# A change to a kernel

A Trainium2 kernel in raw Bass. Each change is traced through the code before it is run; then its result is given, and at the end why.

## The inputs

From the reference program:

~~~python
D_MODEL = 1024
BATCH = 1
SEQ = 512
DEPTH = 1
DEC_BATCH = 8
DEC_SEQ = 4
PAST_LEN = 2048
PAGE_SIZE = 128
HEAD_DIM = 64
EPS = 1e-6
ROPE_THETA = 10000.0
SSM_WIDTH = 512
SSM_GROUP = 16
SSM_GROUPS = SSM_WIDTH // SSM_GROUP
SSM_STATE = 64
DT_MIN = 1e-3
DT_MAX = 1e-1
SWA_Q_HEADS = 4
SWA_KV_HEADS = 2
SWA_REP = SWA_Q_HEADS // SWA_KV_HEADS
SWA_WIDTH = SWA_Q_HEADS * HEAD_DIM
SWA_KV_WIDTH = SWA_KV_HEADS * HEAD_DIM
WINDOW = 128
MEM_TOKENS = 256
MEM_HEADS = 4
MEM_WIDTH = MEM_HEADS * HEAD_DIM
MIX_WIDTH = SSM_WIDTH + SWA_WIDTH + MEM_WIDTH
IN_WIDTH = SSM_WIDTH + SWA_WIDTH + 2 * SWA_KV_WIDTH + MEM_WIDTH
SPLITS = (SSM_WIDTH, SSM_WIDTH + SWA_WIDTH, SSM_WIDTH + SWA_WIDTH + SWA_KV_WIDTH,
          SSM_WIDTH + SWA_WIDTH + 2 * SWA_KV_WIDTH)
PEER_HEADS = 8
PEER_KEYS = 128
PEER_EXPERTS = PEER_KEYS * PEER_KEYS
PEER_TOPK = 16
PEER_QDIM = 256
PEER_HALF = PEER_QDIM // 2
PEER_CHUNK = 256
kernel_name = 'hymba_s5_swa_sink_memx_peer_step'
~~~

The reference program's inputs, by name, type and shape:

~~~text
x_prompt: float32 [1, 512, 1024]
x_sample: float32 [8, 4, 1024]
state_ssm_re: float32 [1, 8, 32, 64]
state_ssm_im: float32 [1, 8, 32, 64]
cache_win_k: float32 [1, 8, 128, 2, 64]
cache_win_v: float32 [1, 8, 128, 2, 64]
cache_mem_k: float32 [1, 8, 256, 4, 64]
cache_mem_v: float32 [1, 8, 256, 4, 64]
mem_prompt: float32 [1, 256, 1024]
norm1_g: float32 [1, 1024]
w_in: float32 [1, 1024, 1280]
ssm_log_dt: float32 [1, 32, 64]
ssm_a_re: float32 [1, 32, 64]
ssm_a_im: float32 [1, 32, 64]
ssm_b_re: float32 [1, 32, 64, 16]
ssm_b_im: float32 [1, 32, 64, 16]
ssm_c_re: float32 [1, 32, 16, 64]
ssm_c_im: float32 [1, 32, 16, 64]
ssm_d: float32 [1, 32, 16]
w_glu: float32 [1, 512, 512]
b_glu: float32 [1, 512]
swa_q_norm: float32 [1, 64]
swa_k_norm: float32 [1, 64]
swa_sinks: float32 [1, 4]
mem_norm_g: float32 [1, 1024]
w_mem_kv: float32 [1, 1024, 512]
mem_q_norm: float32 [1, 64]
mem_k_norm: float32 [1, 64]
w_out: float32 [1, 1024, 1024]
norm2_g: float32 [1, 1024]
peer_wq: float32 [1, 1024, 2048]
peer_k1: float32 [1, 128, 128]
peer_k2: float32 [1, 128, 128]
peer_u: float32 [1, 16384, 1024]
peer_v: float32 [1, 16384, 1024]
~~~

## The kernel

This version passes the check below. Parts that the changes do not touch are left out, as marked.

~~~python
from contextlib import ExitStack
import numpy as np
import concourse.bass as bass
from concourse import mybir
from concourse.alu_op_type import AluOpType as ALU
ACT = mybir.ActivationFunctionType
AX = mybir.AxisListType
F32 = mybir.dt.float32
BF16 = mybir.dt.bfloat16
U32 = mybir.dt.uint32
P = 128
D = 1024
KD = D // P
SEQ, NSEQ, DSEQ = 512, 8, 4
NSMP = NSEQ * DSEQ
T = SEQ + NSMP
NT = 5
ROWS = [P, P, P, P, NSMP]
HD = 64
# ... lines 20 to 22 left out
G, N, C = 32, 64, 16
GP = G // 2
CH = 8
NJ = SEQ // CH
COLS = NJ + NSEQ
# ... lines 28 to 30 left out
PH, PK, TOPK = 8, 128, 16
CAND = 80
BIG = 3.0e38
SLOTS = PH * TOPK
class Chain:
    def __init__(self, eng, sem):
        self.eng, self.sem, self.n = eng, sem, 0
    def __call__(self, ins):
        self.n += 1
        ins.then_inc(self.sem, 1)
        self.eng.wait_ge(self.sem, self.n)
def widen(ap, axis, n):
    v = ap.unsqueeze(axis)
    shape = list(v.shape)
    shape[axis] = n
    return v.broadcast_to(shape)
class Stage:
    def __init__(self, nc, name, side="left"):
        self.nc, self.name, self.side, self.ctx = nc, name, side, ExitStack()
    def __enter__(self):
        self.ctx.__enter__()
        return self
    def __exit__(self, *a):
        return self.ctx.__exit__(*a)
    def sb(self, name, shape, dt=F32):
        return self.ctx.enter_context(self.nc.sbuf_tensor(f"sb_{self.name}_{name}", shape, dt, side=self.side))
    def ps(self, name, shape, dt=F32):
        return self.ctx.enter_context(self.nc.psum_tensor(f"sb_{self.name}_{name}", shape, dt))
    def sem(self, name):
        return self.ctx.enter_context(self.nc.semaphore(f"sb_{self.name}_{name}"))
    def block(self):
        return self.nc.Block()
# ... lines 63 to 94 left out
        s_mm = S.sem("projected")
        s_z = S.sem("evacuated")
        s_u = [S.sem(f"u_stored{i}") for i in range(2)]
# ... lines 98 to 102 left out
        s_out = S.sem("stored")
        s_v = S.sem("dve_chain")
        s_init = S.sem("init")
        rows = ROWS + [P, P]
# ... lines 107 to 138 left out
            def _(pool):
                pool.dma_start(K.x[:, 0:4, :], d["x_tok"][0:SEQ, :].rearrange("(i p) n -> p i n", p=P)).then_inc(s_xtok, 16)
                pool.dma_start(K.x[0:NSMP, 4, :], d["x_tok"][SEQ:T, :]).then_inc(s_xtok, 16)
                pool.dma_start(mem_tok[:, :, :], d["mem_tok"]).then_inc(s_xtok, 16)
                pool.dma_start(K.ident[:, :], d["ident"]).then_inc(s_xtok, 16)
# ... lines 144 to 259 left out
def attend(nc, d, K):
    with Stage(nc, "att") as S:
# ... lines 262 to 276 left out
        es = S.sb("es", [P, 2, 4])
        sc = S.ps("sc", [P, 2048])
        tp = S.ps("tp", [P, 1024])
        ov = S.ps("ov", [P, 2, 512])
        s_in = S.sem("masks_landed")
        s_cache = S.sem("caches_landed")
        s_sc = S.sem("scores")
        s_sm = S.sem("scores_read")
        s_mx = S.sem("maxima")
        s_ex = S.sem("exps")
        s_pr = S.sem("probs")
        s_tp = S.sem("probs_turned")
        s_te = S.sem("turned_out")
        s_ov = S.sem("values")
        s_oe = S.sem("values_out")
        s_v = S.sem("dve_chain")
# ... lines 293 to 307 left out
        with S.block() as block:
            @block.sync
            def _(sp):
                sp.dma_start(mask[:, :], d["mask"]).then_inc(s_in, 16)
                sp.dma_start(sinks[:, :], d["sinks"]).then_inc(s_in, 16)
                sp.dma_start(smask[:, :], d["smask"]).then_inc(s_in, 16)
                sp.dma_start(bmask[:, :], d["bmask"]).then_inc(s_in, 16)
                sp.dma_start(kcT[:, :, :], d["kcT"]).then_inc(s_cache, 16)
                sp.dma_start(vc[:, :, :], d["vc"]).then_inc(s_cache, 16)
                sp.dma_start(mcT[:, :, :, :], d["mcT"]).then_inc(s_cache, 16)
                sp.dma_start(mcv[:, :, :, :], d["mcv"]).then_inc(s_cache, 16)
# ... lines 319 to 350 left out
                def turn(n):
                    kind, i = units[n]
                    h, w, lo = shape(kind, i)
                    pe.wait_ge(s_pr, n + 1)
                    if n >= 1:
                        pe.wait_ge(s_te, n)
                    if h == 4:
                        for x in range(4):
                            for m in range(lo // 128, 2):
                                mm = pe.transpose(tp[:, (2 * x + m) * P:(2 * x + m + 1) * P],
                                                  pr[:, n % 2, x * 256 + m * P:x * 256 + (m + 1) * P], K.ident[:, :])
                    else:
                        pe.transpose(tp[:, 0:P], pr[:, n % 2, 0:P], K.ident[:, :])
                        mm = pe.transpose(tp[0:w - P, P:2 * P], pr[:, n % 2, P:w], K.ident[:, :])
                    mm.then_inc(s_tp, 1)
# ... lines 366 to 412 left out
            def _(dve):
                step = Chain(dve, s_v)
                dve.wait_ge(s_in, 64)
                SCALE = float(HD) ** -0.5
                def maxima(n):
# ... lines 418 to 427 left out
                    elif kind == "mem":
                        ins = dve.tensor_scalar(sm[:, n % 2, :], sc[:, at:at + 1024], SCALE, None, ALU.mult)
                    elif kind == "swin":
                        W = NSEQ * WIN
                        ins = dve.scalar_tensor_tensor(big[:, 0:W + NSMP], sc[:, 0:W + NSMP], SCALE, smask[:, :], ALU.mult, ALU.add)
                    else:
                        ins = dve.scalar_tensor_tensor(big[:, :].rearrange("p (b k) -> p b k", b=NSEQ),
# ... lines 435 to 438 left out
                    if h == 1:
                        k = WIN if kind == "swin" else MEM
                        ins = dve.tensor_reduce(sm[:, n % 2, 0:k], big[:, 0:NSEQ * k].rearrange("p (b k) -> p k b", b=NSEQ), AX.X, ALU.max)
                        if kind == "swin":
                            ins = dve.tensor_copy(sm[:, n % 2, k:k + NSMP], big[:, NSEQ * k:NSEQ * k + NSMP])
# ... lines 444 to 465 left out
            def _(act):
                def exps(n):
                    kind, i = units[n]
                    h, w, lo = shape(kind, i)
                    act.wait_ge(s_mx, n + 1)
                    if n >= 2:
                        act.wait_ge(s_tp, n - 1)
                    src, dst = probs(sm, kind, i, n), probs(pr, kind, i, n)
                    if kind in ("win", "swin"):
                        act.activation(es[:, n % 2, 0:h], es[:, n % 2, 0:h], ACT.Exp)
                    for x in range(h):
                        ins = act.activation(dst[:, x, :], src[:, x, :], ACT.Exp, bias=nm[:, n % 2, x:x + 1],
                                             accum_out=den[:, n % 2, x:x + 1])
                    ins.then_inc(s_ex, 1)
                def evacuate(n):
# ... lines 481 to 485 left out
                    if h == 4:
                        v = lambda t: t.rearrange("p (h m q) -> p h m q", h=4, m=2)[:, :, lo // 128:, :]
                        ins = act.activation(v(prT[:, n % 2, :]), v(tp[:, :]), ACT.Copy)
                    elif kind == "swin":
                        act.activation(prT[:, n % 2, 0:P], tp[:, 0:P], ACT.Copy)
                        ins = act.activation(prT[0:NSMP, n % 2, P:2 * P], tp[0:NSMP, P:2 * P], ACT.Copy)
                    else:
                        ins = act.activation(prT[:, n % 2, 0:2 * P], tp[:, 0:2 * P], ACT.Copy)
# ... lines 494 to 509 left out
def ssm(nc, d, K):
    with Stage(nc, "ssm") as S:
# ... lines 512 to 516 left out
        L = S.sb("L", [P, 3, CH + 1, GP])
# ... lines 518 to 521 left out
        W = S.sb("W", [P, 2, GP, CH, C])
# ... lines 523 to 527 left out
        U = S.sb("U", [P, G, NJ + 2 * NSEQ])
        V = tmp[:, :, :, :, :].rearrange("p a g t c -> p (a g t c)")[:, 0:2 * GP * (NJ + 2 * NSEQ)]\
# ... lines 530 to 543 left out
        s_in = S.sem("params_landed")
# ... lines 545 to 548 left out
        s_v = S.sem("dve_chain")
# ... lines 550 to 556 left out
        s_wt = S.sem("w_turned")
# ... lines 558 to 568 left out
        s_out = S.sem("stored")
# ... lines 570 to 575 left out
        with S.block() as block:
            @block.sync
            def _(sp):
                sp.dma_start(par[:, :, :], d["ssm_par"]).then_inc(s_in, 16)
                sp.dma_start(bc[:, :, :, :], d["ssm_bc"]).then_inc(s_in, 16)
                sp.dma_start(dsk[:, :], d["ssm_d"]).then_inc(s_in, 16)
                sp.dma_start(s0[:, :, :, :], d["ssm_s0"]).then_inc(s_in, 16)
                us = d["u_scratch"]
                sp.dma_start(uch[0:NJ, :, :], us[0:SEQ, :].rearrange("(j t) c -> j t c", t=CH)).then_inc(s_uch, 16)
                sp.wait_ge(s_uz, 1)
                smp = us[SEQ:T, :].rearrange("(b t) c -> b t c", t=DSEQ)
                sp.dma_start(uch[NJ:NJ + NSEQ, 0:DSEQ, :], smp).then_inc(s_uch, 16)
                sp.dma_start(uch[NJ + NSEQ:NC, DSEQ:CH, :], smp).then_inc(s_uch, 16)
                sp.wait_ge(s_z, 1)
                for t in range(CH):
                    o = (CH - 1 - t) * C
                    sp.dma_start(MT[t * C:(t + 1) * C, :, :], ZK[:, :, o:o + P]).then_inc(s_mt, 16)
                sp.wait_ge(s_scan, 1)
                sp.dma_start(d["p_ssm"], fin[:, :, :]).then_inc(s_out, 16)
                sp.wait_ge(s_sf, 1)
                sp.dma_start(d["s_ssm"], sfin[:, :, :, :]).then_inc(s_out, 16)
                sp.wait_ge(s_out, 32)
            @block.scalar
            def _(act):
                act.wait_ge(s_in, 64)
                act.activation(w[:, 0, :], par[:, 0, :], ACT.Exp).then_inc(s_a, 1)
                act.wait_ge(s_b, 1)
                act.activation(w[:, 3, :], w[:, 1, :], ACT.Exp).then_inc(s_a, 1)
# ... lines 604 to 606 left out
                act.activation(ug.rearrange("p g (t c) -> p g t c", c=C), uch[:, :, :].rearrange("p t (g c) -> p g t c", c=C),
                               ACT.Copy).then_inc(s_ug, 1)
                for n, gs in enumerate(ub):
                    act.wait_ge(s_ut, n + 1)
                    k = len(gs)
                    act.activation(U[:, gs[0]:gs[0] + k, :], pp[:, n, 0:k * NC].rearrange("p (g j) -> p g j", j=NC),
                                   ACT.Copy).then_inc(s_ue, 1)
                for n in range(8):
                    act.wait_ge(s_wt, n + 1)
                    act.activation(WT[:, n // 4, (n % 4) * 4:(n % 4) * 4 + 4, :],
                                   pp[:, n, :].rearrange("p (g j) -> p g j", j=P), ACT.Copy).then_inc(s_we, 1)
                for n in range(8):
                    act.wait_ge(s_kt, n + 1)
                    act.activation(ZK[:, :, (CH - 1) * C:].rearrange("p (a m e) x -> p a e m x", m=4, e=2)[:, n // 2, n % 2, :, :], pp[0:C, n, :].rearrange("p (g j) -> p g j", j=P),
                                   ACT.Copy).then_inc(s_ke, 1)
                for n, gs in enumerate(vb):
                    act.wait_ge(s_vm, n + 1)
                    k = len(gs)
                    act.activation(V[:, :, gs[0]:gs[0] + k, :].rearrange("p r g j -> p g r j"),
                                   pp[:, n, 0:k * 2 * NC].rearrange("p (g r j) -> p g r j", r=2, j=NC),
                                   ACT.Copy).then_inc(s_ve, 1)
                for n in range(8):
                    act.wait_ge(s_ym, n + 1)
                    act.activation(K.y[0:COLS, :, :].rearrange("p t (a m e c) -> p a e m t c", m=4, e=2, c=C)[:, n // 2, n % 2, :, :, :],
                                   pp[0:COLS, n, :].rearrange("p (g t c) -> p g t c", t=CH, c=C), ACT.Gelu).then_inc(s_ye, 1)
            @block.vector
            def _(dve):
# ... lines 634 to 638 left out
                dve.wait_ge(s_in, 64)
# ... lines 640 to 643 left out
                for n, quarter in enumerate((0.0, 0.25)):
# ... lines 645 to 654 left out
                    ins = dve.tensor_scalar(r, r, 3.1415925, -3.1415925, ALU.min, ALU.max)
                    if n:
                        ins.then_inc(s_b, 1)
# ... lines 658 to 697 left out
                for t in range(CH):
                    ins = dve.tensor_copy(Lrev[:, :, t, :], L[:, 0:2, CH - 1 - t, :])
# ... lines 700 to 726 left out
                tt(k0, k0, dI[:, :, :], ALU.add).then_inc(s_z, 1)
# ... lines 728 to 735 left out
                tt(sfin[:, :, :, :], sfin[:, :, :, :], v, ALU.add).then_inc(s_sf, 1)
            @block.gpsimd
            def _(pool):
                n = 0
                pool.memset(uch[NJ:NC, :, :], 0.0).then_inc(s_uz, 1)
                pool.wait_ge(s_in, 64)
                pool.wait_ge(s_wt, 8)
# ... lines 743 to 747 left out
                for j in range(NJ):
                    pool.wait_ge(s_g, n)
                    pool.tensor_tensor(prod[:, :, :, :], A8[:, :, :, :], widen(SPv[:, :, :, j], 1, 2), ALU.mult).then_inc(s_g, 1)
                    n += 1
                    pool.wait_ge(s_g, n)
                    pool.tensor_tensor(part[:, :, :], prod[:, :, 0, :], prod[:, :, 1, :], ALU.add).then_inc(s_g, 1)
                    n += 1
                    pool.wait_ge(s_g, n)
                    dst = SPv[:, :, :, j + 1] if j + 1 < NJ else fin[:, :, :]
                    pool.tensor_tensor(dst, part[:, :, :], V[:, :, :, j], ALU.add).then_inc(s_g, 1)
# ... lines 758 to 761 left out
            def _(pe):
# ... lines 763 to 768 left out
                for n in range(8):
# ... lines 770 to 774 left out
                    mm.then_inc(s_wt, 1)
# ... lines 776 to 808 left out
def mix(nc, d, K):
    with Stage(nc, "mix", "right") as S:
# ... lines 811 to 819 left out
        pq = S.ps("pq", [P, 4, 512])
        s_in = S.sem("glu_landed")
# ... lines 822 to 824 left out
        s_gm = S.sem("glu_summed")
        s_sg = S.sem("sigmoids")
        s_gl = S.sem("glu_done")
        s_om = S.sem("out_summed")
        s_h = S.sem("residual")
# ... lines 830 to 837 stand in the diff
            def _(sp):
                sp.dma_start(wg[:, :, :], d["w_glu"]).then_inc(s_in, 16)
# ... lines 840 to 845 stand in the diff
                    kc, th = n // 2, n % 2
                    if n >= 4:
                        pe.wait_ge(s_ye, n - 3)
                    for t in range(4):
                        mm = pe.transpose(pq[:, n % 4, t * COLS:(t + 1) * COLS],
                                          K.y[0:COLS, th * 4 + t, kc * P:(kc + 1) * P], K.ident[:COLS, :COLS])
                    mm.then_inc(s_yt, 1)
                pe.wait_ge(s_in, 48)
                pe.wait_ge(s_ye, 8)
                for n in range(8):
                    co, th = n // 2, n % 2
                    if n >= 4:
                        pe.wait_ge(s_sg, n - 3)
                    for kc in range(4):
                        mm = pe.matmul(pq[:, n % 4, 0:4 * COLS], wg[:, kc, co * P:(co + 1) * P],
                                       yT[:, kc, th * 4:(th + 1) * 4, :], start=(kc == 0), stop=(kc == 3))
# ... lines 862 to 876 stand in the diff
                        pe.wait_ge(s_h, i - 1)
                    for k in range(KD):
                        for c in range(2):
# ... lines 880 to 888 stand in the diff
                    kc, th = n // 2, n % 2
                    act.wait_ge(s_yt, n + 1)
                    act.activation(yT[:, kc, th * 4:(th + 1) * 4, :], pq[:, n % 4, 0:4 * COLS].rearrange("p (t j) -> p t j", j=COLS),
                                   ACT.Copy).then_inc(s_ye, 1)
                act.wait_ge(s_in, 48)
                for n in range(8):
                    co = n // 2
                    act.wait_ge(s_gm, n + 1)
                    if n >= 2:
# ... lines 898 to 918 stand in the diff
                for n in range(8):
                    co, th = n // 2, n % 2
                    dve.wait_ge(s_sg, n + 1)
                    prompt = K.mixedT[:, co, 0:SEQ].rearrange("p (j t) -> p t j", t=CH)[:, th * 4:(th + 1) * 4, :]
                    ins = dve.tensor_tensor(prompt, yT[:, co, th * 4:(th + 1) * 4, 0:NJ], sg[:, n % 2, :, 0:NJ], ALU.mult)
                    if th == 0:
                        smp = K.mixedT[:, co, SEQ:T].rearrange("p (b t) -> p t b", t=DSEQ)
                        ins = dve.tensor_tensor(smp, yT[:, co, 0:DSEQ, NJ:COLS], sg[:, n % 2, :, NJ:COLS], ALU.mult)
                    ins.then_inc(s_gl, 1)
                for i in range(NT):
                    r = ROWS[i]
                    dve.wait_ge(s_om, i + 1)
                    dve.tensor_tensor(K.x[:r, i, :], K.x[:r, i, :], pp[:r, i % 2, :, :].rearrange("p a b -> p (a b)"),
                                      ALU.add).then_inc(s_h, 1)
                    dve.wait_ge(s_std, i + 1)
# ... lines 934 to 947 stand in the diff
        left = S.sb("left", [P, 4, PK])
        cand = S.sb("cand", [P, PH, CAND])
        cleft = S.sb("cleft", [P, 4, CAND])
# ... lines 951 to 1043 stand in the diff
                    tt(cand[:r, :, 16:72].rearrange("p h (a b) -> p h a b", b=8), widen(v1[:, :, 1:8], 3, 8),
                       widen(v2[:, :, 0:8], 2, 7), ALU.add)
                    tt(cand[:r, :, 72:80], v1[:, :, 8:16], v2[:, :, 0:1].broadcast_to([r, PH, 8]), ALU.add)
                    step(dve.tensor_copy(idxb[:r, :, :], idx[:r, :, :]))
                    p8 = pos[:r, :].rearrange("p (h k) -> p h k", k=TOPK)
                    for b in range(2):
                        hs = range(b * 4, b * 4 + 4)
                        for h in hs:
                            ins = dve.max(top[:r, h, 0:8], cand[:r, h, :])
                        step(ins)
                        for h in hs:
                            dve.max_index(p8[:, h, 0:8], top[:r, h, 0:8], cand[:r, h, :])
                            ins = dve.match_replace(cleft[:r, h % 4, :], top[:r, h, 0:8], cand[:r, h, :], -BIG)
                        step(ins)
                        for h in hs:
                            ins = dve.max(top[:r, h, 8:16], cleft[:r, h % 4, :])
                        step(ins)
# ... lines 1061 to 1068 stand in the diff
                    step(dve.tensor_copy(F[1], t32[:r, :]))
                    step(ts(F[1], F[1], -8.0, 0.0, ALU.add, ALU.max))
                    step(dve.scalar_tensor_tensor(F[1], F[0], -64.0, F[1], ALU.add, ALU.max))
                    ts(F[2], F[1], 1.0, 8.0, ALU.min, ALU.mult)
                    step(dve.scalar_tensor_tensor(F[3], F[1], -8.0, F[0], ALU.mult, ALU.add))
                    step(tt(F[3], F[3], F[2], ALU.subtract))
                    dve.tensor_copy(rcb[:r, 0, :], F[1])
                    step(ts(rcb[:r, 1, :], F[3], 0.0, None, ALU.max))
# ... lines 1077 to 1217 stand in the diff
def build(nc, d):
    K = Kept()
    with Stage(nc, "kept") as S:
        K.x = S.sb("x", [P, NT, D])
        K.ident = S.sb("ident", [P, P])
        K.eps = S.sb("eps", [P, 1])
        with Stage(nc, "mixing", "right") as M:
# ... lines 1225 to 1229 left out
                K.mv = H.sb("mv", [P, 2, 256])
                project(nc, d, K)
                attend(nc, d, K)
            K.y = M.sb("y", [NJ + 2 * NSEQ, CH, UW])
            ssm(nc, d, K)
# ... lines 1235 to 1245 stand in the diff
    inv = (10000.0 ** (-np.arange(half, dtype=np.float32) / half)).astype(np.float32)
    pos = np.concatenate([np.arange(SEQ), np.tile(2048 + np.arange(DSEQ), NSEQ)]).astype(np.float32)
    ang = pos[:, None] * inv[None, :]
    rope = np.zeros((P, NT, 2, HD), np.float32)
    for i in range(NT):
# ... lines 1251 to 1261 left out
    return {
# ... lines 1263 to 1266 left out
        "iota": np.tile(np.arange(TOPK, dtype=np.float32), (P, 1)),
        "ident": np.eye(P, dtype=np.float32),
        "ident4": np.tile(np.eye(NSMP, dtype=np.float32), (4, 1)),
# ... lines 1270 to 1331 left out
def returned(r):
    ps, ss = r["p_ssm"], r["s_ssm"]
# ... lines 1334 to 1349 left out
~~~

## The check

Each version is built for the chip and then run in the instruction-level simulator with its race detector on. The run must end, and the outputs must be finite and agree with the reference within bounds. A version can fail by a data race, a semaphore race, a deadlock, NaN or inf, wrong values, a read of memory that it has not written, or a refusal by the build. The simulator fills memory that was never written with NaN and refuses most reads of bytes that still belong to an earlier tile.

## Change 1, to the kernel above

~~~diff
--- before.py
+++ after.py
@@ -830,8 +830,6 @@
         s_ss = S.sem("squares")
         s_std = S.sem("std")
         s_xn = S.sem("normed")
-        s_xt = S.sem("normed_turned")
-        s_xe = S.sem("normed_out")
         s_v = S.sem("dve_chain")
         with S.block() as block:
             @block.sync
@@ -840,6 +838,7 @@
                 sp.dma_start(bg[:, :], d["b_glu"]).then_inc(s_in, 16)
                 sp.dma_start(g2[:, :], d["g2"]).then_inc(s_in, 16)
                 sp.dma_start(wo[:, :, :], d["w_out"]).then_inc(s_wo, 16)
+                sp.dma_start(K.wq[:, :, :], d["wq"]).then_inc(K.s_wq, 16)
             @block.tensor
             def _(pe):
                 for n in range(8):
@@ -862,15 +861,6 @@
                     mm.then_inc(s_gm, 1)
                 pe.wait_ge(s_wo, 16)
                 pe.wait_ge(s_gl, 8)
-                def turn(i):
-                    r = ROWS[i]
-                    pe.wait_ge(s_xn, i + 1)
-                    if i >= 2:
-                        pe.wait_ge(s_xe, i - 1)
-                    for k in range(KD):
-                        mm = pe.transpose(pq[:, (i % 2) * 2 + k // 4, (k % 4) * P:(k % 4) * P + r],
-                                          K.xn[:r, i, k * P:(k + 1) * P], K.ident[:r, :r])
-                    mm.then_inc(s_xt, 1)
                 for i in range(NT):
                     r = ROWS[i]
                     if i >= 2:
@@ -880,9 +870,6 @@
                             mm = pe.matmul(pp[:r, i % 2, c, :], K.mixedT[:, k, i * P:i * P + r], wo[:, k, c * 512:(c + 1) * 512],
                                            start=(k == 0), stop=(k == KD - 1))
                     mm.then_inc(s_om, 1)
-                    if i >= 1:
-                        turn(i - 1)
-                turn(NT - 1)
             @block.scalar
             def _(act):
                 for n in range(8):
@@ -898,21 +885,12 @@
                         act.wait_ge(s_gl, n - 1)
                     act.activation(sg[:, n % 2, :, :], pq[:, n % 4, 0:4 * COLS].rearrange("p (t j) -> p t j", j=COLS),
                                    ACT.Sigmoid, bias=bg[:, co:co + 1]).then_inc(s_sg, 1)
-                def out(i):
-                    r = ROWS[i]
-                    act.wait_ge(s_xt, i + 1)
-                    act.activation(K.xnT[:, :, i * P:i * P + r],
-                                   pq[:, (i % 2) * 2:(i % 2) * 2 + 2, :].rearrange("p a (b t) -> p (a b) t", t=P)[:, :, :r],
-                                   ACT.Copy).then_inc(s_xe, 1)
                 for i in range(NT):
                     r = ROWS[i]
                     act.wait_ge(s_h, i + 1)
                     act.activation(square[:r, :], K.x[:r, i, :], ACT.Square, accum_out=ss[:r, i:i + 1]).then_inc(s_ss, 1)
                     act.wait_ge(s_ss, i + 1)
                     act.activation(ss[:r, i:i + 1], ss[:r, i:i + 1], ACT.Sqrt, bias=K.eps[:r, 0:1], scale=1.0 / D).then_inc(s_std, 1)
-                    if i >= 1:
-                        out(i - 1)
-                out(NT - 1)
             @block.vector
             def _(dve):
                 step = Chain(dve, s_v)
@@ -934,14 +912,31 @@
                     step(dve.reciprocal(ss[:r, i:i + 1], ss[:r, i:i + 1]))
                     dve.scalar_tensor_tensor(K.xn[:r, i, :], K.x[:r, i, :], ss[:r, i:i + 1], g2[:r, :], ALU.mult,
                                              ALU.mult).then_inc(s_xn, 1)
-def route(nc, d, K):
-    with Stage(nc, "route") as S:
-        wq = S.sb("wq", [P, KD, PH * 256])
+def experts(nc, d, K):
+    with Stage(nc, "peer") as S:
+        RU, RV, RD = 7, 8, 4
+        GRP = TOPK
+        order = [4, 0, 1, 2, 3]
+        count = [SLOTS // 4 if i == 4 else SLOTS for i in order]
+        first = [sum(count[:k]) for k in range(NT + 1)]
+        steps = [(k, s) for k in range(NT) for s in range(count[k])]
+        NS, NG = len(steps), len(steps) // GRP
+        NH2 = 2 * PH
+        U = S.sb("U", [P, RU, D])
+        V = S.sb("V", [P, RV, D])
+        dg = S.sb("dg", [P, RD, P])
+        a = S.sb("a", [P, 2, GRP])
+        ga = S.sb("ga", [P, 2, GRP])
+        wt = S.sb("wt", [P, 2, GRP])
+        ident4 = S.sb("ident4", [P, NSMP])
+        xs = S.sb("xs", [P, D])
+        es = S.sb("es", [P, SLOTS // 4], U32)
+        gs = S.sb("gs", [P, SLOTS // 4])
         keys = S.sb("keys", [P, 2, PK])
-        qT = S.sb("qT", [P, 2 * PH, T])
+        xnT = S.sb("xnT", [P, KD, P])
+        qT = S.sb("qT", [P, NH2, P])
         iota = S.sb("iota", [P, TOPK], BF16)
         iotaf = S.sb("iotaf", [P, TOPK])
-        NH2 = 2 * PH
         val = S.sb("val", [P, NH2, TOPK])
         idx = S.sb("idx", [P, NH2, TOPK], U32)
         idxb = S.sb("idxb", [P, NH2, TOPK], BF16)
@@ -951,93 +946,109 @@
         top = S.sb("top", [P, PH, TOPK])
         pos = S.sb("pos", [P, SLOTS], U32)
         t32 = S.sb("t32", [P, SLOTS], U32)
-        f = S.sb("f", [P, 5, SLOTS])
+        f = S.sb("f", [P, 4, SLOTS])
         rcb = S.sb("rcb", [P, 2, SLOTS], BF16)
         hot = S.sb("hot", [P, SLOTS, TOPK], BF16)
-        pick = S.sb("pick", [P, SLOTS, TOPK], BF16)
         ex = S.sb("ex", [P, PH, TOPK])
         dn = S.sb("dn", [P, PH])
+        acc = S.ps("acc", [P, 2, 512])
         pq = S.ps("pq", [P, 2, 512])
-        pqs = S.ps("pqs", [P, 2, 512])
         psc = S.ps("psc", [P, 4, 512])
-        s_wq = [S.sem(f"wq{k}_landed") for k in range(4)]
         s_keys = S.sem("keys_landed")
+        s_xs = S.sem("sample_rows_spread")
+        s_es = S.sem("sample_experts_spread")
+        s_gs = S.sem("sample_gates_spread")
+        s_xt = S.sem("rows_turned")
+        s_xe = S.sem("rows_out")
         s_qm = S.sem("queries_summed")
         s_qe = S.sem("queries_out")
         s_sc = S.sem("scores")
         s_sr = S.sem("scores_read")
-        s_e = S.sem("exps")
-        s_d = S.sem("differences")
-        s_v = S.sem("dve_chain")
+        s_df = S.sem("differences")
+        s_ex = S.sem("exps")
+        s_id = S.sem("experts_known")
+        s_gt = S.sem("gates_known")
+        s_u = [S.sem(f"u_landed{n}") for n in range(RU)]
+        s_v = [S.sem(f"v_landed{n}") for n in range(RV)]
+        s_dot = S.sem("dots")
+        s_ga = S.sem("gelus")
+        s_wt = S.sem("weights")
+        s_dg = S.sem("diagonals")
+        s_mm = S.sem("summed")
+        s_y = S.sem("result")
+        s_out = S.sem("stored")
+        s_ch = S.sem("dve_chain")
+        TURN, QUERY, SCORE = 0, (8, 14, 20, 26), (30, 32, 34, 36)
+        TURN_OUT, QUERY_OUT, EXPS = 2, (11, 17, 23, 29), 96
+        BEST, SUMS, NUMBERS, GATES, RESULT = (56, 62, 68, 74), 82, 92, 8, 15
         with S.block() as block:
             @block.sync
             def _(sp):
                 sp.dma_start(keys[:, :, :], d["keys"]).then_inc(s_keys, 16)
                 sp.dma_start(iotaf[:, :], d["iota"]).then_inc(s_keys, 16)
-                for q in range(4):
-                    sp.dma_start(wq[:, :, q * 512:(q + 1) * 512], d["wq"][:, :, q * 512:(q + 1) * 512]).then_inc(s_wq[q], 16)
-            @block.tensor
-            def _(pe):
-                for m in range(NH2):
-                    if m % 4 == 0:
-                        pe.wait_ge(s_wq[m // 4], 16)
-                    if m >= 2:
-                        pe.wait_ge(s_qe, m - 1)
-                    for k in range(KD):
-                        pe.matmul(pq[:, m % 2, :], wq[:, k, m * P:(m + 1) * P], K.xnT[:, k, 0:SEQ], start=(k == 0), stop=(k == KD - 1))
-                        mm = pe.matmul(pqs[:, m % 2, 0:NSMP], wq[:, k, m * P:(m + 1) * P], K.xnT[:, k, SEQ:T],
-                                       start=(k == 0), stop=(k == KD - 1))
-                    mm.then_inc(s_qm, 1)
-                pe.wait_ge(s_keys, 32)
-                pe.wait_ge(s_qe, NH2)
-                for i in range(NT):
-                    r = ROWS[i]
-                    for b in range(4):
-                        n = i * 4 + b
-                        if n >= 4:
-                            pe.wait_ge(s_sr, n - 3)
-                        for m in range(4):
-                            hh = b * 4 + m
-                            mm = pe.matmul(psc[:r, b, m * P:(m + 1) * P], qT[:, hh, i * P:i * P + r], keys[:, hh % 2, :],
-                                           start=True, stop=True)
-                        mm.then_inc(s_sc, 1)
-            @block.scalar
-            def _(act):
-                for m in range(NH2):
-                    act.wait_ge(s_qm, m + 1)
-                    act.activation(qT[:, m, 0:SEQ], pq[:, m % 2, :], ACT.Copy)
-                    act.activation(qT[:, m, SEQ:T], pqs[:, m % 2, 0:NSMP], ACT.Copy).then_inc(s_qe, 1)
-                for i in range(NT):
-                    r = ROWS[i]
-                    act.wait_ge(s_d, i + 1)
-                    act.activation(ex[:r, :, :], ex[:r, :, :], ACT.Exp).then_inc(s_e, 1)
+                sp.dma_start(ident4[:, :], d["ident4"]).then_inc(s_keys, 16)
+                spread = [(slice(q * NSMP, (q + 1) * NSMP), slice(q * SLOTS // 4, (q + 1) * SLOTS // 4)) for q in range(4)]
+                for t, c in spread:
+                    sp.dma_start(xs[t, :], K.xn[0:NSMP, 4, :]).then_inc(s_xs, 16)
+                sp.wait_ge(s_id, 1)
+                for t, c in spread:
+                    sp.dma_start(es[t, :], K.expert[0:NSMP, 4, c]).then_inc(s_es, 16)
+                sp.wait_ge(s_gt, 1)
+                for t, c in spread:
+                    sp.dma_start(gs[t, :], K.gate[0:NSMP, 4, c]).then_inc(s_gs, 16)
+                for k, i in enumerate(order):
+                    sp.wait_ge(s_y, k + 1)
+                    dst = d["y_s"] if i == 4 else d["y_p"][i * P:(i + 1) * P, :]
+                    sp.dma_start(dst, K.x[:ROWS[i], i, :]).then_inc(s_out, 16)
+                sp.wait_ge(s_out, 16 * NT)
+            @block.gpsimd
+            def _(pool):
+                LAG = GRP // 2
+                def rows(n):
+                    k, s = steps[n]
+                    return K.expert[:, order[k], s:s + 1] if k else es[:, s:s + 1]
+                pool.wait_ge(s_es, 64)
+                for n in range(NS + LAG):
+                    if n < NS:
+                        k, s = steps[n]
+                        if k and s == 0:
+                            pool.wait_ge(s_id, k + 1)
+                        if n >= RU:
+                            pool.wait_ge(s_dot, n - RU + 1)
+                        pool.indirect_dma_start(U[:, n % RU, :], None, d["peer_u"],
+                                                bass.IndirectOffsetOnAxis(ap=rows(n), axis=0)).then_inc(s_u[n % RU], 16)
+                    m = n - LAG
+                    if m >= 0:
+                        if m >= RV:
+                            pool.wait_ge(s_mm, m - RV + 1)
+                        pool.indirect_dma_start(V[:, m % RV, :], None, d["peer_v"],
+                                                bass.IndirectOffsetOnAxis(ap=rows(m), axis=0)).then_inc(s_v[m % RV], 16)
             @block.vector
             def _(dve):
-                step = Chain(dve, s_v)
+                step = Chain(dve, s_ch)
                 tt, ts = dve.tensor_tensor, dve.tensor_scalar
-                dve.wait_ge(s_keys, 32)
-                step(dve.tensor_copy(iota[:, :], iotaf[:, :]))
-                for i in range(NT):
-                    r = ROWS[i]
-                    for b in range(4):
-                        n = i * 4 + b
-                        dve.wait_ge(s_sc, n + 1)
-                        hh = [b * 4 + m for m in range(4)]
-                        sc = [psc[:r, b, m * P:(m + 1) * P] for m in range(4)]
-                        for m in range(4):
-                            ins = dve.max(val[:r, hh[m], 0:8], sc[m])
-                        step(ins)
-                        for m in range(4):
-                            dve.max_index(idx[:r, hh[m], 0:8], val[:r, hh[m], 0:8], sc[m])
-                            ins = dve.match_replace(left[:r, m, :], val[:r, hh[m], 0:8], sc[m], -BIG)
-                        ins.then_inc(s_sr, 1)
-                        dve.wait_ge(s_sr, n + 1)
-                        for m in range(4):
-                            ins = dve.max(val[:r, hh[m], 8:16], left[:r, m, :])
-                        step(ins)
-                        for m in range(4):
-                            ins = dve.max_index(idx[:r, hh[m], 8:16], val[:r, hh[m], 8:16], left[:r, m, :])
-                        step(ins)
+                def best(k, b):
+                    r = ROWS[order[k]]
+                    n = 4 * k + b
+                    dve.wait_ge(s_sc, n + 1)
+                    hh = [b * 4 + m for m in range(4)]
+                    sc = [psc[:r, b, m * P:(m + 1) * P] for m in range(4)]
+                    for m in range(4):
+                        ins = dve.max(val[:r, hh[m], 0:8], sc[m])
+                    step(ins)
+                    for m in range(4):
+                        dve.max_index(idx[:r, hh[m], 0:8], val[:r, hh[m], 0:8], sc[m])
+                        ins = dve.match_replace(left[:r, m, :], val[:r, hh[m], 0:8], sc[m], -BIG)
+                    ins.then_inc(s_sr, 1)
+                    dve.wait_ge(s_sr, n + 1)
+                    for m in range(4):
+                        ins = dve.max(val[:r, hh[m], 8:16], left[:r, m, :])
+                    step(ins)
+                    for m in range(4):
+                        ins = dve.max_index(idx[:r, hh[m], 8:16], val[:r, hh[m], 8:16], left[:r, m, :])
+                    step(ins)
+                def sums(k):
+                    r = ROWS[order[k]]
                     v = val[:r, :, :].rearrange("p (h e) k -> p h e k", e=2)
                     v1, v2 = v[:, :, 0, :], v[:, :, 1, :]
                     tt(cand[:r, :, 0:16], v2, v1[:, :, 0:1].broadcast_to([r, PH, 16]), ALU.add)
@@ -1061,8 +1072,11 @@
                         for h in hs:
                             ins = dve.max_index(p8[:, h, 8:16], top[:r, h, 8:16], cleft[:r, h % 4, :])
                         step(ins)
-                    tt(ex[:r, :, :], top[:r, :, :], top[:r, :, 0:1].broadcast_to([r, PH, TOPK]), ALU.subtract).then_inc(s_d, 1)
-                    F = [f[:r, n, :] for n in range(5)]
+                    tt(ex[:r, :, :], top[:r, :, :], top[:r, :, 0:1].broadcast_to([r, PH, TOPK]), ALU.subtract).then_inc(s_df, 1)
+                def numbers(k):
+                    i = order[k]
+                    r = ROWS[i]
+                    F = [f[:r, n, :] for n in range(4)]
                     dve.tensor_copy(F[0], pos[:r, :])
                     step(ts(t32[:r, :], pos[:r, :], 56.0, None, ALU.add))
                     step(ts(t32[:r, :], t32[:r, :], 3, None, ALU.logical_shift_right))
@@ -1077,141 +1091,165 @@
                     ib = idxb[:r, :, :].rearrange("p (h e) k -> p h e k", e=2)
                     for e in range(2):
                         step(tt(hot[:r, :, :], widen(rcb[:r, e, :], 2, TOPK), widen(iota[:r, :], 1, SLOTS), ALU.is_equal))
-                        step(tt(pick[:r, :, :].rearrange("p (h k) j -> p h k j", k=TOPK),
-                                hot[:r, :, :].rearrange("p (h k) j -> p h k j", k=TOPK),
-                                widen(ib[:, :, e, :], 2, TOPK), ALU.mult))
-                        step(dve.tensor_reduce(F[e], pick[:r, :, :], AX.X, ALU.add))
-                    dve.scalar_tensor_tensor(K.expert[:r, i, :], F[0], float(PK), F[1], ALU.mult, ALU.add)
-                    dve.wait_ge(s_e, i + 1)
+                        h4 = hot[:r, :, :].rearrange("p (h k) j -> p h k j", k=TOPK)
+                        step(tt(h4, h4, widen(ib[:, :, e, :], 2, TOPK), ALU.mult))
+                        step(dve.tensor_reduce(F[e], hot[:r, :, :], AX.X, ALU.add))
+                    dve.scalar_tensor_tensor(K.expert[:r, i, :], F[0], float(PK), F[1], ALU.mult, ALU.add).then_inc(s_id, 1)
+                def gates(k):
+                    i = order[k]
+                    r = ROWS[i]
+                    dve.wait_ge(s_ex, k + 1)
                     step(dve.tensor_reduce(dn[:r, :], ex[:r, :, :], AX.X, ALU.add))
                     step(dve.reciprocal(dn[:r, :], dn[:r, :]))
-                    step(tt(K.gate[:r, i, :].rearrange("p (h k) -> p h k", k=TOPK), ex[:r, :, :], widen(dn[:r, :], 2, TOPK), ALU.mult))
-def experts(nc, d, K):
-    with Stage(nc, "peer") as S:
-        RU, RV = 8, 16
-        GRP = TOPK
-        steps = [(i, s) for i in range(4) for s in range(SLOTS)] + [(4, s) for s in range(SLOTS // 4)]
-        NS = len(steps)
-        NG = NS // GRP
-        U = S.sb("U", [P, RU, D])
-        V = S.sb("V", [P, RV, D])
-        dg = S.sb("dg", [P, 4, P])
-        a = S.sb("a", [P, 2, GRP])
-        ga = S.sb("ga", [P, 2, GRP])
-        wt = S.sb("wt", [P, 2, GRP])
-        ident4 = S.sb("ident4", [P, NSMP])
-        xs = S.sb("xs", [P, D])
-        es = S.sb("es", [P, SLOTS // 4], U32)
-        gs = S.sb("gs", [P, SLOTS // 4])
-        junk = S.sb("junk", [P, 2, D])
-        acc = S.ps("acc", [P, 2, 2, 512])
-        s_in = S.sem("sample_spread")
-        s_u = [S.sem(f"u_landed{n}") for n in range(RU)]
-        s_vv = [S.sem(f"v_landed{n}") for n in range(RV)]
-        s_dot = S.sem("dots")
-        s_ga = S.sem("gelus")
-        s_wt = S.sem("weights")
-        s_dg = S.sem("diagonals")
-        s_mm = S.sem("summed")
-        s_y = S.sem("result")
-        s_out = S.sem("stored")
-        def group(n):
-            return steps[n][0]
-        with S.block() as block:
-            @block.sync
-            def _(sp):
-                sp.dma_start(ident4[:, :], d["ident4"]).then_inc(s_in, 16)
-                for q in range(4):
-                    t = slice(q * NSMP, (q + 1) * NSMP)
-                    c = slice(q * (SLOTS // 4), (q + 1) * (SLOTS // 4))
-                    sp.dma_start(xs[t, :], K.xn[0:NSMP, 4, :]).then_inc(s_in, 16)
-                    sp.dma_start(es[t, :], K.expert[0:NSMP, 4, c]).then_inc(s_in, 16)
-                    sp.dma_start(gs[t, :], K.gate[0:NSMP, 4, c]).then_inc(s_in, 16)
-                for i in range(4):
-                    sp.wait_ge(s_y, i + 1)
-                    sp.dma_start(d["y_p"][i * P:(i + 1) * P, :], K.x[:, i, :]).then_inc(s_out, 16)
-                sp.wait_ge(s_y, 5)
-                sp.dma_start(d["y_s"], K.x[0:NSMP, 4, :]).then_inc(s_out, 16)
-                sp.wait_ge(s_out, 80)
-            @block.gpsimd
-            def _(pool):
-                LAG = GRP // 2
-                def rows(n):
-                    i, s = steps[n]
-                    return K.expert[:, i, s:s + 1] if i < 4 else es[:, s:s + 1]
-                pool.wait_ge(s_in, 16 * 13)
-                for n in range(NS + LAG):
-                    if n < NS:
-                        if n >= RU:
-                            pool.wait_ge(s_dot, n - RU + 1)
-                        pool.indirect_dma_start(U[:, n % RU, :], None, d["peer_u"],
-                                                bass.IndirectOffsetOnAxis(ap=rows(n), axis=0)).then_inc(s_u[n % RU], 16)
-                    m = n - LAG
-                    if m >= 0:
-                        if m >= RV:
-                            pool.wait_ge(s_mm, m - RV + 1)
-                        pool.indirect_dma_start(V[:, m % RV, :], None, d["peer_v"],
-                                                bass.IndirectOffsetOnAxis(ap=rows(m), axis=0)).then_inc(s_vv[m % RV], 16)
-            @block.vector
-            def _(dve):
-                dve.wait_ge(s_in, 16 * 13)
+                    tt(K.gate[:r, i, :].rearrange("p (h k) -> p h k", k=TOPK), ex[:r, :, :], widen(dn[:r, :], 2, TOPK),
+                       ALU.mult).then_inc(s_gt, 1)
                 def weights(g):
-                    i, s = steps[g * GRP]
-                    gate = K.gate[:, i, s:s + GRP] if i < 4 else gs[:, s:s + GRP]
+                    k, s = steps[g * GRP]
+                    if s == 0:
+                        if k:
+                            dve.wait_ge(s_gt, k + 1)
+                        else:
+                            dve.wait_ge(s_gs, 64)
+                    gate = K.gate[:, order[k], s:s + GRP] if k else gs[:, s:s + GRP]
                     dve.wait_ge(s_ga, g + 1)
                     if g >= 2:
                         dve.wait_ge(s_dg, GRP * (g - 1))
-                    dve.tensor_tensor(wt[:, g % 2, :], ga[:, g % 2, :], gate, ALU.mult).then_inc(s_wt, 1)
-                def result(i):
+                    tt(wt[:, g % 2, :], ga[:, g % 2, :], gate, ALU.mult).then_inc(s_wt, 1)
+                def result(k):
+                    i = order[k]
                     r = ROWS[i]
-                    dve.wait_ge(s_mm, min((i + 1) * SLOTS, NS))
-                    dve.tensor_tensor(K.x[:r, i, :], K.x[:r, i, :], acc[:r, i % 2, :, :].rearrange("p a b -> p (a b)"),
-                                      ALU.add).then_inc(s_y, 1)
+                    dve.wait_ge(s_mm, first[k + 1])
+                    tt(K.x[:r, i, :], K.x[:r, i, :], acc[:r, :, :].rearrange("p a b -> p (a b)"), ALU.add).then_inc(s_y, 1)
+                dve.wait_ge(s_keys, 48)
+                step(dve.tensor_copy(iota[:, :], iotaf[:, :]))
+                for b in range(4):
+                    best(0, b)
+                sums(0)
+                numbers(0)
+                gates(0)
+                dve.wait_ge(s_xs, 64)
                 for n in range(NS):
-                    i, s = steps[n]
+                    k, s = steps[n]
                     g = n // GRP
                     if n % GRP == 0 and g >= 2:
                         dve.wait_ge(s_ga, g - 1)
                     if n % GRP == 1 and g >= 1:
                         weights(g - 1)
-                    if i >= 1 and s == 2 * GRP - 1:
-                        result(i - 1)
+                    if k and s == GATES:
+                        gates(k)
+                    if k and s == RESULT:
+                        result(k - 1)
+                    if k + 1 < NT:
+                        at = (2, 6, 10, 14) if k == 0 else BEST
+                        if s in at:
+                            best(k + 1, at.index(s))
+                        if s == (20 if k == 0 else SUMS):
+                            sums(k + 1)
+                        if s == (24 if k == 0 else NUMBERS):
+                            numbers(k + 1)
                     dve.wait_ge(s_u[n % RU], 16 * (n // RU + 1))
-                    if n >= 2:
-                        dve.wait_ge(s_dot, n - 1)
-                    x = K.xn[:, i, :] if i < 4 else xs[:, :]
-                    dve.tensor_tensor_reduce(junk[:, n % 2, :], U[:, n % RU, :], x, 1.0, 0.0, ALU.mult, ALU.add,
+                    x = K.xn[:, order[k], :] if k else xs[:, :]
+                    dve.tensor_tensor_reduce(U[:, n % RU, :], U[:, n % RU, :], x, 1.0, 0.0, ALU.mult, ALU.add,
                                              a[:, g % 2, n % GRP:n % GRP + 1]).then_inc(s_dot, 1)
                 weights(NG - 1)
-                result(4)
+                result(NT - 1)
             @block.scalar
             def _(act):
-                for g in range(NG):
-                    act.wait_ge(s_dot, GRP * (g + 1))
-                    if g >= 2:
-                        act.wait_ge(s_wt, g - 1)
-                    act.activation(ga[:, g % 2, :], a[:, g % 2, :], ACT.Gelu).then_inc(s_ga, 1)
-                    act.wait_ge(s_wt, g + 1)
-                    for k in range(GRP):
-                        n = g * GRP + k
-                        if n >= 4:
-                            act.wait_ge(s_mm, n - 3)
-                        i = steps[n][0]
-                        dst, src = (dg[:, n % 4, :], K.ident[:, :]) if i < 4 else (dg[:, n % 4, 0:NSMP], ident4[:, :])
-                        act.activation(dst, src, ACT.Copy, scale=wt[:, g % 2, k:k + 1]).then_inc(s_dg, 1)
+                def turned_out(k):
+                    r = ROWS[order[k]]
+                    act.wait_ge(s_xt, k + 1)
+                    act.activation(xnT[:, :, 0:r], pq[:, :, :].rearrange("p a (b t) -> p (a b) t", t=P)[:, :, 0:r],
+                                   ACT.Copy).then_inc(s_xe, 1)
+                def queries_out(k, b):
+                    r = ROWS[order[k]]
+                    act.wait_ge(s_qm, 4 * k + b + 1)
+                    act.activation(qT[:, 4 * b:4 * b + 4, 0:r], pq[:, b % 2, :].rearrange("p (m t) -> p m t", t=P)[:, :, 0:r],
+                                   ACT.Copy).then_inc(s_qe, 1)
+                def exps(k):
+                    r = ROWS[order[k]]
+                    act.wait_ge(s_df, k + 1)
+                    act.activation(ex[:r, :, :], ex[:r, :, :], ACT.Exp).then_inc(s_ex, 1)
+                for k in range(2):
+                    turned_out(k)
+                    for b in range(4):
+                        queries_out(k, b)
+                exps(0)
+                for n in range(NS):
+                    k, s = steps[n]
+                    g = n // GRP
+                    if s == (GRP if k == 0 else EXPS) and k + 1 < NT:
+                        exps(k + 1)
+                    if k and k + 1 < NT:
+                        if s == TURN_OUT:
+                            turned_out(k + 1)
+                        if s in QUERY_OUT:
+                            queries_out(k + 1, QUERY_OUT.index(s))
+                    if n % GRP == 0:
+                        act.wait_ge(s_dot, GRP * (g + 1))
+                        if g >= 2:
+                            act.wait_ge(s_wt, g - 1)
+                        act.activation(ga[:, g % 2, :], a[:, g % 2, :], ACT.Gelu).then_inc(s_ga, 1)
+                        act.wait_ge(s_wt, g + 1)
+                    if n >= RD:
+                        act.wait_ge(s_mm, n - RD + 1)
+                    dst, src = (dg[:, n % RD, :], K.ident[:, :]) if k else (dg[:, n % RD, 0:NSMP], ident4[:, :])
+                    act.activation(dst, src, ACT.Copy, scale=wt[:, g % 2, n % GRP:n % GRP + 1]).then_inc(s_dg, 1)
             @block.tensor
             def _(pe):
+                def turn(k):
+                    i = order[k]
+                    r = ROWS[i]
+                    if k:
+                        pe.wait_ge(s_qe, 4 * k)
+                    for c in range(KD):
+                        mm = pe.transpose(pq[:, c // 4, (c % 4) * P:(c % 4) * P + r], K.xn[:r, i, c * P:(c + 1) * P], K.ident[:r, :r])
+                    mm.then_inc(s_xt, 1)
+                def queries(k, b):
+                    r = ROWS[order[k]]
+                    if b == 0:
+                        pe.wait_ge(s_xe, k + 1)
+                        if k == 0:
+                            pe.wait_ge(K.s_wq, 16)
+                    if b >= 2:
+                        pe.wait_ge(s_qe, 4 * k + b - 1)
+                    for m in range(4):
+                        for c in range(KD):
+                            mm = pe.matmul(pq[:, b % 2, m * P:m * P + r], K.wq[:, c, (4 * b + m) * P:(4 * b + m + 1) * P],
+                                           xnT[:, c, 0:r], start=(c == 0), stop=(c == KD - 1))
+                    mm.then_inc(s_qm, 1)
+                def scores(k, b):
+                    r = ROWS[order[k]]
+                    pe.wait_ge(s_qe, 4 * k + b + 1)
+                    if k:
+                        pe.wait_ge(s_sr, 4 * (k - 1) + b + 1)
+                    for m in range(4):
+                        hh = b * 4 + m
+                        mm = pe.matmul(psc[:r, b, m * P:(m + 1) * P], qT[:, hh, 0:r], keys[:, hh % 2, :], start=True, stop=True)
+                    mm.then_inc(s_sc, 1)
+                pe.wait_ge(s_keys, 48)
+                for k in range(2):
+                    turn(k)
+                    for b in range(4):
+                        queries(k, b)
+                    for b in range(4):
+                        scores(k, b)
                 for n in range(NS):
-                    i, s = steps[n]
-                    r = ROWS[i]
+                    k, s = steps[n]
+                    r = ROWS[order[k]]
+                    if k and k + 1 < NT:
+                        if s == TURN:
+                            turn(k + 1)
+                        if s in QUERY:
+                            queries(k + 1, QUERY.index(s))
+                        if s in SCORE:
+                            scores(k + 1, SCORE.index(s))
                     pe.wait_ge(s_dg, n + 1)
-                    pe.wait_ge(s_vv[n % RV], 16 * (n // RV + 1))
-                    if s == 0 and i >= 2:
-                        pe.wait_ge(s_y, i - 1)
-                    end = s == (SLOTS if i < 4 else SLOTS // 4) - 1
+                    pe.wait_ge(s_v[n % RV], 16 * (n // RV + 1))
+                    if k and s == 0:
+                        pe.wait_ge(s_y, k)
                     for c in range(2):
-                        mm = pe.matmul(acc[:r, i % 2, c, :], dg[:, n % 4, 0:r], V[:, n % RV, c * 512:(c + 1) * 512],
-                                       start=(s == 0), stop=end)
+                        mm = pe.matmul(acc[:r, c, :], dg[:, n % RD, 0:r], V[:, n % RV, c * 512:(c + 1) * 512],
+                                       start=(s == 0), stop=(s == count[k] - 1))
                     mm.then_inc(s_mm, 1)
 class Kept:
     pass
@@ -1235,11 +1273,9 @@
             K.xn = S.sb("xn", [P, NT, D])
             K.expert = S.sb("expert", [P, NT, SLOTS], U32)
             K.gate = S.sb("gate", [P, NT, SLOTS])
-            R = Stage(nc, "routing").__enter__()
-            K.xnT = R.sb("xnT", [P, KD, T])
+            K.wq = S.sb("wq", [P, KD, PH * 256])
+            K.s_wq = S.sem("wq_landed")
             mix(nc, d, K)
-        route(nc, d, K)
-        R.__exit__(None, None, None)
         experts(nc, d, K)
 def constants():
     half = HD // 2
~~~

### Trace

1. The hunks, in diff order.
   - `mix` semaphores: drops `s_xt`, `s_xe`.
   - `mix` sync: one added load of `K.wq`, counted on `K.s_wq`.
   - `mix` tensor and scalar: `turn` and `out` go, the users of `pq` and `K.xnT` in the last phase.
   - `route` is merged into `experts`: RU 7, RV 8, order `[4,0,1,2,3]`, per-tile `xnT`, `qT`; `pick`, `junk` and `f`'s fifth row go.
   - PSUM: `acc` 2 banks, `pq` 2, `psc` 4.
   - All five engine programs of `experts` are rewritten.
   - `build`: `K.wq` and `K.s_wq` in the kept stage; `K.xnT` and `route` go.

2. Removed waits in `mix`. `s_xt`/`s_xe` guarded only `pq` and `K.xnT`, both unused after the sigmoids. `pe.wait_ge(s_h, i - 1)` still guards `pp`, and `s_ss`/`s_std`/`s_h` remain. The final `K.xn` write increments `s_xn`, which nothing awaits. Is it ordered before `experts`? The boundary is the same block end that ordered the old last `K.xnT` write, whose final `s_xe` no one awaited, before `route` read it. The new read relies on that same boundary.

3. `K.wq` crosses blocks. Its only reader is `queries`, and PE executes `pe.wait_ge(K.s_wq, 16)` at k=0, b=0. The semaphore belongs to the kept stage, so it outlives both blocks. The row is 8·2048·4 = 65536 bytes; the Trainium skill's HWDGE descriptor limit is 65,535 descriptors per engine, and 128 such rows over 16 engines stay far below it.

4. SBUF in `experts`, in bytes.
   - Kept: x 20480, ident 512, eps 4, xn 20480, expert 2560, gate 2560, wq 65536 = 112132.
   - Rings and step buffers: U 28672, V 32768, dg 2048, a/ga/wt 384, ident4 64, xs 4096, es and gs 256 = 68288.
   - Routing: keys 1024, xnT 4096, qT 8192, iota and iotaf 96, val and idx 2048, idxb 512, left 2048, cand 2560, cleft 1280, top/pos/t32 1536, f 2048, rcb 512, hot 4096, ex 512, dn 32 = 30592.
   - Sum 211012 against about 208 KiB. It fits with about 1,800 to spare, enough for small padding.

   `mix` itself cannot be fully summed, since its tiles are left out. PSUM is 2+2+4 = 8 banks exactly.

5. Constants: count = `[32,128,128,128,128]`, first = `[0,32,160,288,416,544]`, NS = 544, NG = 34. Every tile begins on a group of 16, so a group never spans tiles.

6. Prologue on PE, ACT and DVE. `turn(0)` fills both `pq` banks; `turned_out(0)` raises `s_xe` to 1; `queries(0,0)` waits for it. `queries(0,2)` reuses bank 0 after `s_qe` ≥ 1, `queries(0,3)` bank 1 after 2. `turn(1)` waits `s_qe` ≥ 4. Could `queries_out(1,b)` overwrite `qT` while `scores(0,b)` reads it? Its `s_qm` comes from PE matmuls issued after those scores, and the Trainium skill's TensorE page says MATMULs complete in program order. The same argument covers `xnT` under `turned_out(1)`. `scores(1,b)` waits `s_sr` ≥ b+1, raised after bank b's last PSUM read in `best(0,b)`.

7. Accumulation groups. In `queries` four groups share one bank, but each finishes its eight matmuls before the next `start`; clearing bits leaves finished data. `acc` has one group open per bank.

8. Gather rings, with V shrunk to 8 slots: can the pool block itself? At iteration n it issues U[n], needing dot n−7, then V[n−8], needing matmul n−16. At n = 32 that is matmul 16, group 1. It needs dots 16..31 and `weights(1)`, which DVE runs at n = 33 before waiting for U[33]. U[32] has just been issued, so DVE gets there. At n = 80, matmul 64 needs `weights(4)` at DVE 81, again reachable with U[80]. At n = 543 the wanted matmul 527 belongs to group 32, whose weights come at DVE step 529. The margin holds for each residue, because the group of n−16 needs no dot beyond n.

9. Slot reuse: U is now written in place by the dot. The next gather into slot n%7 waits for `s_dot`, attached to that very instruction; input and output patterns are equal. `a[:, g%2]` is protected by `s_ga` ≥ g−1, `ga` by `s_wt` ≥ g−1, `wt` by `s_dg` ≥ 16(g−1), `dg` by `s_mm` ≥ n−3. Each slot semaphore has one gather outstanding.

10. Tile 0 interleaving. ACT at n = 16 waits `s_df` ≥ 2 from `sums(1)` at DVE step 20. Does DVE need ACT beyond 16? `weights(0)` at 17 needs gelu 0, already done, and U[19] needs V[10]'s wait on matmul 2, whose diagonal is done. DVE reaches 20. `numbers(1)` at 24 precedes the pool's wait `s_id` ≥ 2 at n = 32 without needing U[32].

11. A middle tile, k = 2. PE s=0 `turn(3)` needs `s_qe` ≥ 12, reached at ACT s=29 of tile 1. ACT s=2 needs that turn. PE s=8 needs `s_xe` ≥ 4 from ACT s=2; ACT s=11 needs PE s=8. PE s=20 and 26 need ACT s=11 and 17. PE s=36 needs `s_qe` 16 from ACT s=29. DVE s=74 needs PE to reach s=36; that needs group 2's weights at DVE s=49. ACT s=96 needs `sums` at DVE s=82. No edge runs backwards.

12. Tile boundary and the single `acc`. PE at s=0 of tile k waits `s_y` ≥ k from `result(k-1)` at DVE s=15. That needs the previous tile's last matmul, whose V is issued at pool s=7. The pool's first dependence on the held matmul is V[s=8] at its s=16, after U[15]; DVE at 15 requires only U[14]. It is released. At the end `result(4)` waits 544.

13. Gates. `gates(k)` at s=8 needs `exps(k)`, at ACT 16 of tile 0 or 96 of the preceding tile, both earlier. The first group's weights at s=17 then find `s_gt` ≥ k+1; tile 0 waits `s_gs` ≥ 64. `ex` is rewritten by `sums(k+1)` long after, with chained waits between.

14. First writes. `xs`, `es`, `gs` receive four 32-row slices, 128 partitions, each awaited at 64. ACT reads `ident4` without its own wait, but `s_wt` comes from DVE after `s_keys` ≥ 48. For k=0 only 32 columns of `dg`, `xnT`, `qT` are written, and only those are read. `hot` in place replaces `pick` with a chained wait on either side; `F` uses indices 0 to 3 only.

15. No fault is found. The riskiest new access is the in-place U dot beside the shortened V ring, closed by `pool.wait_ge(s_dot, n - RU + 1)` and the count in step 8. Residual risk is the `mix` space total and the narrow SBUF margin. The forecast is a pass.

Verdict before the run: it passes the check (chance of passing: 86 in 100).

### Result

The version passed the check.

## Why change 1 passed

A near version was refused by the build:

~~~text
AssertionError: ran out of SBUF while allocating tensor sb_peer_f (dt.float32[128, 4, 128]); need 2048B, have 736B (base=228608, top=229344)
  line 1369, in program: build(nc, d)
  line 1281, in build: experts(nc, d, K)
  line 949, in experts: f = S.sb("f", [P, 4, SLOTS])
  line 56, in sb: return self.ctx.enter_context(self.nc.sbuf_tensor(f"sb_{self.name}_{name}", shape, dt, side=self.side))
~~~

From that version to this one:

~~~diff
--- before.py
+++ after.py
@@ -915,5 +915,5 @@
 def experts(nc, d, K):
     with Stage(nc, "peer") as S:
-        RU, RV, RD = 7, 10, 4
+        RU, RV, RD = 7, 8, 4
         GRP = TOPK
         order = [4, 0, 1, 2, 3]
@@ -950,5 +950,4 @@
         rcb = S.sb("rcb", [P, 2, SLOTS], BF16)
         hot = S.sb("hot", [P, SLOTS, TOPK], BF16)
-        pick = S.sb("pick", [P, SLOTS, TOPK], BF16)
         ex = S.sb("ex", [P, PH, TOPK])
         dn = S.sb("dn", [P, PH])
@@ -1093,8 +1092,7 @@
                     for e in range(2):
                         step(tt(hot[:r, :, :], widen(rcb[:r, e, :], 2, TOPK), widen(iota[:r, :], 1, SLOTS), ALU.is_equal))
-                        step(tt(pick[:r, :, :].rearrange("p (h k) j -> p h k j", k=TOPK),
-                                hot[:r, :, :].rearrange("p (h k) j -> p h k j", k=TOPK),
-                                widen(ib[:, :, e, :], 2, TOPK), ALU.mult))
-                        step(dve.tensor_reduce(F[e], pick[:r, :, :], AX.X, ALU.add))
+                        h4 = hot[:r, :, :].rearrange("p (h k) j -> p h k j", k=TOPK)
+                        step(tt(h4, h4, widen(ib[:, :, e, :], 2, TOPK), ALU.mult))
+                        step(dve.tensor_reduce(F[e], hot[:r, :, :], AX.X, ALU.add))
                     dve.scalar_tensor_tensor(K.expert[:r, i, :], F[0], float(PK), F[1], ALU.mult, ALU.add).then_inc(s_id, 1)
                 def gates(k):
~~~

SBUF space is where it could most easily have broken; the builder's message gives the deciding rule, an allocation must fit between `base` and `top`.

In the near version `f` asks 2048 B with `base=228608, top=229344`, leaving 736 B. The tensors listed before `f` come to 212068 B there, so `base` holds 16540 B more: probably the 16 KiB scratch that the Trainium skill's SBUF page describes, plus padding.

With `RU, RV, RD = 7, 8, 4`, `V` shrinks by two slots of 4096 B and `base` before `f` becomes 220416. Adding `f` 2048, `rcb` 512, `hot` 4096, `ex` 512 and `dn` 32 gives 227616, 1728 B under `top`. Keeping `pick` (4096 B) or one more `V` slot would give 231712 (not run), so both cuts are needed.

The cuts stay correct in code. `pool.wait_ge(s_mm, m - RV + 1)` holds each gather until its shortened slot is consumed. `step(tt(h4, h4, ...))` reads and writes one pattern, and its wait precedes the `tensor_reduce` of `hot`; that reduce is itself stepped before `hot` is rewritten for the next `e`.

On a chip. No chip run of this version is shown, and a pass in the simulator leaves that open.

The trace in hindsight. The forecast was right. Step 4 decided it, but with a slip: it counts `ident4` as 64 B, while `[P, NSMP]` with 32 columns of F32 is 128 B. The sum is 211076 B, which leaves about 1,750 B against about 212,800 before padding; the message's `base` leaves 1728 B.

Step 8 also recounts: V[24] at pool 32 needs matmul 16, whose weights come at DVE 33, before the wait for U[33]. Step 14's in-place `hot` is the other real risk, and its chained waits close it.

The slip in step 4 does not change its conclusion.

Step 2 rested on an inferred ordering at the block's end, and step 4 left the space of `mix` unsummed because its tiles are left out; the pass settles both for the checker.

To carry over. When a merge of two stages keeps a large weight tensor resident beside gather rings, add every live tensor in bytes against the builder's limit, with padding. For each ring cut to fit, count whether the slot wait can still be met before the producer blocks.
